# A change to a kernel

A Trainium2 kernel in raw Bass. Each change is traced through the code before it is run; then its result is given, and at the end why.

## The inputs

From the reference program:

~~~python
D_MODEL = 2048
BATCH = 1
SEQ = 256
DEPTH = 1
HEAD_DIM = 128
SB_HEADS = D_MODEL // (2 * HEAD_DIM)
RET_HEADS = D_MODEL // (2 * HEAD_DIM)
SB_WIDTH = SB_HEADS * HEAD_DIM
RET_WIDTH = RET_HEADS * HEAD_DIM
MIX_WIDTH = SB_WIDTH + RET_WIDTH
IN_WIDTH = 4 * SB_WIDTH + 4 * RET_WIDTH
Q_BLOCK = 128
RET_CHUNK = 128
ROPE_BASE = 10000.0
EPS = 1e-6
DEPTH_2 = 2
N_MEM = 256
SC_WIDTH = 1024
SC_KERNEL = 3
SSD_HEADS = 32
SSD_HEAD_DIM = 64
SSD_WIDTH = SSD_HEADS * SSD_HEAD_DIM
SSD_STATE = 128
SSD_GROUPS = 4
SSD_CONV = 4
SSD_CHUNK = 128
SSD_CONV_DIM = SSD_WIDTH + 2 * SSD_GROUPS * SSD_STATE
DT_MIN = 0.001
DT_MAX = 0.1
MLA_HEADS = 16
MLA_Q_RANK = 768
MLA_KV_RANK = 512
MLA_NOPE = 128
MLA_ROPE = 64
MLA_V = 128
MLA_WIDTH = MLA_HEADS * MLA_V
ROPE_THETA = 10000.0
MEM_HEADS = 4
MEM_HEAD_DIM = 128
MEM_WIDTH = MEM_HEADS * MEM_HEAD_DIM
EVEN_SPLITS = (SC_WIDTH, SC_WIDTH, SC_WIDTH, SC_WIDTH,
               SSD_WIDTH, SSD_CONV_DIM, SSD_HEADS, MEM_WIDTH, MEM_WIDTH)
def setup_inputs(seed=0):
    out = dict(first_inputs(seed))
    for name, value in second_inputs(seed + 1).items():
        if name != "x":
            out[name + "_2"] = value
    return out
def setup_inputs(seed=0):
    import zlib
    import numpy as np
    out = dict(_drawn_inputs(seed))
    spreads = {}
    factors = {'norm_gain': 3.391,
     'sb_q_gain': 8.0,
     'sb_k_gain': 8.0,
     'ret_norm_gain': 7.405,
     'mem_norm_w_2': 8.0,
     'ssd_conv_b_2': 7.192,
     'mem_k0_2': 4.096,
     'mem_v0_2': 3.28,
     'norm1_w_2': 6.436,
     'mla_q_norm_w_2': 8.0,
     'mla_kv_norm_w_2': 8.0,
     'mem_k1_2': 3.47,
     'mem_v1_2': 2.791}
    for name, (base, spread) in spreads.items():
        noise = np.random.default_rng([zlib.crc32(name.encode()), seed]).standard_normal(out[name].shape)
        drawn = base * np.exp(spread * noise) if base else spread * noise
        out[name] = __import__('jax').numpy.asarray(drawn.astype(out[name].dtype))
    for name, factor in factors.items():
        out[name] = (out[name] * factor).astype(out[name].dtype)
    return out
~~~

## The kernel

This version passes the check below. Parts that the changes do not touch are left out, as marked.

~~~python
from contextlib import ExitStack, contextmanager
import numpy as np
import concourse.bass as bass
from concourse import mybir
F32 = mybir.dt.float32
F32R = mybir.dt.float32r
I32 = mybir.dt.int32
ALU = mybir.AluOpType
ACT = mybir.ActivationFunctionType
AX = mybir.AxisListType.X
NP = 128
S = 256
KT = 16
HD = 128
D_MODEL = KT * NP
EPS = 1e-6
# ... lines 17 to 27 left out
def layout(*parts):
    at, found = 0, {}
    for name, n in parts:
        found[name] = at
        at += n
    return found, at
VEC, NVEC = layout(("c", 16), ("norm_gain", 16), ("b_ada", 48), ("ret_gain", 8), ("sb_q_gain", 1), ("sb_k_gain", 1),
                   ("mem_norm", 16), ("norm0", 16), ("norm1", 16), ("final_norm", 16), ("q_norm", 6), ("kv_norm", 4),
                   ("sc_w", 24), ("ssd_w", 96), ("ssd_b", 24), ("ssd_norm", 16), ("ssd_d", 16),
                   ("dt_bias", 1), ("a_log", 1))
CON, NCON = layout(("ones", 128), ("ident", 128), ("rot64", 128), ("dup", 128), ("rotdup", 128), ("mask", 384),
                   ("inv_freq", 1))
# ... lines 40 to 46 stand in the diff
ANGLE, C_SQ, C_RS, C_H, ROPE_T = 36, 34, 44, 46, 68
NTILE = 81
BA, BB, BC, BD = range(4)
class Gemm:
    def __init__(self, kt, blocks, src, x, cols=512, ready=None):
        self.chunks, self.blocks, self.src, self.x, self.cols, self.ready = kt // 2, blocks, src, x, cols, ready
        self.body = 1
# ... lines 54 to 58 left out
class Link:
    def __init__(self, eng, sem):
        self.eng, self.sem, self.n = eng, sem, 0
    def __call__(self, ins):
        self.n += 1
        ins.then_inc(self.sem, 1)
        self.eng.wait_ge(self.sem, self.n)
def at(start, n):
    return slice(start, start + n) if isinstance(start, int) else bass.ds(start, n)
@contextmanager
def turns(eng, n):
    if n == 1:
        yield 0
    else:
        with eng.Fori(0, n) as i:
            yield i
def rows2(w, row, col, cols):
    return w[at(row, 2 * NP), at(col, cols)].rearrange("(k p) n -> p k n", p=NP)
def columns(w, col0, cols=512):
    def src(block, chunk):
        return rows2(w, 2 * NP * chunk, col0 + block * cols, cols)
    return src
def build(nc, io):
    with ExitStack() as ctx:
        top = [-(-nc.sbuf_base // 64) * 64]
        def sb(name, shape, dt=F32, place=None):
            size = 4
            for n in shape[1:]:
                size *= n
            if place is None:
                place = top[0]
                top[0] += -(-size // 32) * 32
            assert place + size <= nc.sbuf_usable_end, name
            return nc.alloc_sbuf_tensor_at(name, shape, dt, offset=place)
        def sem(name):
            return ctx.enter_context(nc.semaphore(name))
        raw = sb("raw", [NP, SLOTS, 2, 512])
        w_hi = sb("w_hi", [NP, SLOTS, 2, 512], F32R)
        w_lo = sb("w_lo", [NP, SLOTS, 2, 512], F32R)
        xT = sb("xT", [NP, KT, S])
        kv_place = top[0]
        memkv = sb("memkv", [NP, 16, S])
        hA = sb("hA", [NP, KT, S], F32R)
        lA = sb("lA", [NP, KT, S], F32R)
        p_place = top[0]
        P = sb("P", [NP, NTILE, S])
        W = sb("W", [NP, 2048])
        vec = sb("vec", [NP, NVEC])
# ... lines 107 to 121 stand in the diff
        cqL = sb("cqL", [NP, 6, S], F32R, place=in_p(ZC + 6))
        kvH = sb("kvH", [NP, 4, S], F32R, place=kv_place)
        kvL = sb("kvL", [NP, 4, S], F32R, place=kv_place + 4 * S * 4)
        pos_i = sb("pos_i", [NP, S], I32, place=in_p(ANGLE + 6))
        psG = ctx.enter_context(nc.psum_tensor("psG", [NP, 2 * SETS, 512], F32))
        psH = ctx.enter_context(nc.psum_tensor("psH", [NP, 4, 512], F32))
        def V(name, i=0, n=1):
            return vec[:, at(VEC[name] + i, n)]
        def C(name, n=NP, rows=slice(0, NP)):
            return con[rows, CON[name]:CON[name] + n]
        def C1(name, n=NP):
            return con1[:, CON1[name]:CON1[name] + n]
        def tiles(t, n=1):
            return P[:, at(t, n), :].rearrange("p t s -> p (t s)")
        ones, ident = C("ones"), C("ident")
        raw_loaded = [sem(f"raw_loaded{i}") for i in range(SLOTS)]
# ... lines 138 to 149 stand in the diff
            "cv_acc cv_tap cv_e cv_s cv_done xt xd_done "
            "ss_G ss_gm ss_cb ss_arg ss_exp ss_M ss_y ss_o yb_e yb_y yb_sq yb_ss yb_rs yb_done "
            "ma_s ma_mx ma_p ma_pn ma_t ma_pt ma_o ma_y sc_cv sc_tap sc_e sc_done f2_e f2_y f2_ya f2_hi f2_lo "
            "rp_red rp_tab rk_rot rk_done rq_rot rq_done cn_sq cn_ss cn_rs cn_h cn_hi cn_lo "
            "ml_s ml_mx ml_p ml_pn ml_t ml_pt ml_o ml_y zc_e zc_done f3_y f3_hi f3_lo fin_sq fin_ss fin_rs fin_y"
        ).split()}
        def from_a(k):
            return hA[:, k, :], lA[:, k, :]
        def norm_ready(n):
            return lambda chunk: (q["nm_lo"], 16 * n + 2 * chunk + 2)
        def mem_src(block, chunk):
            return rows2(io["mem_w"], block * (KT * NP) + 2 * NP * chunk, 0, 512)
        h1 = dict(x=from_a, ready=norm_ready(1))
        G_MEM = Gemm(KT, 4, mem_src, from_a, ready=norm_ready(0))
        G_SBQK = Gemm(KT, 4, columns(io["w_in"], 0), **h1)
        G_SBV = Gemm(KT, 2, columns(io["w_in"], 2048), **h1)
        G_RTQK = Gemm(KT, 4, columns(io["w_in"], 4096), **h1)
        G_RTV = Gemm(KT, 2, columns(io["w_in"], 6144), **h1)
        G_SBZ = Gemm(KT, 2, columns(io["w_in"], 3072), **h1)
        G_RTZ = Gemm(KT, 2, columns(io["w_in"], 7168), **h1)
        G_OUT = Gemm(KT, 4, columns(io["w_out"], 0), from_a, ready=lambda c: (q["f1_lo"], c // 2 + 1))
        h2 = dict(x=from_a, ready=norm_ready(2))
        G_DT = Gemm(KT, 1, columns(io["w_in0"], 9216, NP), cols=NP, **h2)
        G_X0 = Gemm(KT, 2, columns(io["w_in0"], 6144), **h2)
        G_X1 = Gemm(KT, 4, columns(io["w_in0"], 7168), **h2)
        G_SZ0 = Gemm(KT, 2, columns(io["w_in0"], 4096), **h2)
        G_SZ1 = Gemm(KT, 2, columns(io["w_in0"], 5120), **h2)
        G_M = Gemm(KT, 2, columns(io["w_in0"], 9248), **h2)
        G_CZ = Gemm(KT, 2, columns(io["w_in0"], 3072), **h2)
        G_CV = Gemm(KT, 2, columns(io["w_in0"], 2048), **h2)
        G_CC = Gemm(KT, 2, columns(io["w_in0"], 1024), **h2)
        G_CB = Gemm(KT, 2, columns(io["w_in0"], 0), **h2)
        def from_ab(k):
            return from_a(k) if k < KT else (hB[:, k - KT, :], lB[:, k - KT, :])
        G_OUT0 = Gemm(28, 4, columns(io["w_out0"], 0), from_ab,
# ... lines 185 to 200 left out
        for before, g in zip(ORDER, ORDER[1:]):
            g.c0, g.b0 = before.c0 + before.blocks * before.chunks, before.b0 + before.blocks
        def landed(eng, g, blocks=None):
            eng.wait_ge(evacuated, g.b0 + (g.blocks if blocks is None else blocks) + SETS)
        def set_of(g, bb):
            return SETS * ((g.b0 + bb) % SETS)
        def load_weights(sp, g):
            with turns(sp, g.bodies) as i:
                for bb in range(g.body):
                    for c in range(g.chunks):
                        n = g.c0 + bb * g.chunks + c
                        per = g.body * g.chunks
                        src = g.src(i * g.body + bb, c)
                        sp.wait_ge(lo_ready, i * per + (n + 1))
# ... lines 215 to 229 left out
        def run_split(eng, split, g, hook=None, then=None, evacuate=None):
            per = g.body * g.chunks
            same = then is not None and then.cols == g.cols
            def turn(i, last):
                for bb in range(g.body):
# ... lines 235 to 243 left out
                    if evacuate:
                        done = g.c0 + (bb + 1) * g.chunks
                        eng.wait_ge(chunk_used, i * per + (done + CREDIT))
# ... lines 247 to 252 left out
        def run_products(pe, g, hook=None):
            per = g.body * g.chunks
            with turns(pe, g.bodies) as i:
                for bb in range(g.body):
                    bank = set_of(g, bb)
                    pe.wait_ge(evacuated, i * g.body + (g.b0 + bb + 1))
                    for c in range(g.chunks):
                        n = g.c0 + bb * g.chunks + c
                        s = n % SLOTS
                        if g.ready:
                            pe.wait_ge(*g.ready(c))
                        pe.wait_ge(lo_ready, i * per + (n + 1 + CREDIT))
                        for kk in range(2):
                            k = 2 * c + kk
                            x_hi, x_lo = g.x(k)
                            for f in range(g.cols // NP):
                                hi, lo = (w[:, s, kk, f * NP:f * NP + NP] for w in (w_hi, w_lo))
                                out = psG[:, bank + f // 2, (f % 2) * S:(f % 2 + 1) * S]
                                end = k == 2 * g.chunks - 1 and (f % 2 == 1 or f == g.cols // NP - 1)
                                nc.tensor.matmul(out, hi, x_hi, start=k == 0 and f % 2 == 0, stop=False)
                                nc.tensor.matmul(out, hi, x_lo, start=False, stop=False)
                                last = nc.tensor.matmul(out, lo, x_hi, start=False, stop=end)
                            if kk == 1:
                                last.then_inc(chunk_used, 1)
                            if hook:
                                hook(i, bb, k)
        def copy_out(tile0, per_block=4, last=None):
            def evacuate(block, bank):
                n = per_block
                out = P[:, at(tile0 + block * n, n), :]
                src = psG[:, bank:bank + 2, :].rearrange("p b (h s) -> p (b h) s", h=2)[:, 0:n, :]
                return nc.scalar.activation(out, src, ACT.Copy)
            return evacuate
        sb_a, sb_qk, sb_vt, sb_z = W[:, 0:1024], W[:, 1024:2048], work1[:, 0:512], work1[:, 512:1280]
        sb_sp, sb_v = work1[:, 1280:2048], work1[:, 1280:1792]
        rt_a, rt_qk, rt_vt, rt_at, rt_d, rt_v = sb_a, sb_qk, sb_vt, sb_z, sb_sp, sb_v
        GATED1 = [(SBQ, SBZ), (SBQ + 4, SBZ + 4), (RTQ, RTZ), (RTQ + 4, RTZ + 4)]
        ss_g, ss_d = W[:, 0:384], W[:, 384:1920].rearrange("p (j s) -> p j s", j=4)
        xdt = tiles(XDT, 16).rearrange("p (b c) -> p b c", b=2)
# ... lines 292 to 297 stand in the diff
            return P[:, SCB:SCB + 2, :] if n < MEM_HEADS else W[:, 512:1024].rearrange("p (b s) -> p b s", b=2)
        def mem_pt(n):
            return P[:, SCB + 2:SCB + 4, :] if n < MEM_HEADS else W[:, 1024:1536].rearrange("p (b s) -> p b s", b=2)
        def mem_tiles(n):
            layer, h = divmod(n, MEM_HEADS)
            return 8 * layer + h, 8 * layer + 4 + h, MQ + h
        def ml_z(k):
            return W[:, 512 + 384 * k:896 + 384 * k]
        def ml_pt(k):
            return W[:, 1280 + 384 * k:1664 + 384 * k]
        def q_tile(n):
            return QT + 3 * (n // 2) + n % 2
        block = ctx.enter_context(nc.Block())
        @block.sync
        def _(sp):
# ... lines 313 to 320 stand in the diff
                sp.dma_start(out[:, 4 * g:4 * g + 4, :], P[:, 4 * g:4 * g + 4, :]).then_inc(stored, 16)
# ... lines 322 to 343 stand in the diff
            pool.wait_ge(q["sb_y"], 4 + 1)
            pool.wait_ge(loaded["con1"], 16)
            landed(pool, G_RTV)
            cos2 = C1("cos", S).unsqueeze(1).broadcast_to([NP, 2, S])
            with turns(pool, 4) as i:
                pool.wait_ge(q["rt_y"], i + 1)
                nc.gpsimd.tensor_copy(rt_v, tiles(i * 2 + RTV, 2)).then_inc(q["rt_v"], 1)
                for part, t in enumerate((RTQ, RTK)):
                    nc.gpsimd.tensor_tensor(rt_a[:, part * 512:part * 512 + 512].rearrange("p (h s) -> p h s", h=2),
                                            P[:, at(i * 2 + t, 2), :], cos2, ALU.mult).then_inc(q["rt_t0"], 1)
            landed(pool, G_OUT0)
            pool.dma_start(pos_i[:, :], io["pos"]).then_inc(loaded["pos"], 16)
            pool.dma_start(C("mask", 384), io["mask_odd"]).then_inc(loaded["mask_odd"], 16)
        @block.scalar
        def _(act):
            f = nc.scalar.activation
# ... lines 360 to 377 stand in the diff
                    if shift is None:
                        f(hA[:, t, :], norm_h(t), ACT.Copy).then_inc(q["nm_hi"], 1)
                    else:
                        f(hA[:, t, :], norm_h(t), ACT.Identity, bias=shift[:, t:t + 1]).then_inc(q["nm_hi"], 1)
            def norm_root(dst, src, width, name, value):
                link(f(dst, src, ACT.Ln, scale=1.0 / width, bias=EPS))
                f(dst, dst, ACT.Exp, scale=-0.5).then_inc(q[name], value)
            def first(g):
                split_first(act, split_hi, g)
# ... lines 387 to 405 stand in the diff
                    act.wait_ge(q["sb_y"], n + 1)
                    f(sb_a[:, 0:512], tiles(n * 2 + SBQ, 2), ACT.Square).then_inc(q["sb_sq"], 1)
                    f(sb_a[:, 512:1024], tiles(n * 2 + SBK, 2), ACT.Square).then_inc(q["sb_sq"], 1)
                if p == 3:
                    act.wait_ge(q["sb_ssq"], n + 1)
                    f(sb_a.rearrange("p (b s) -> p b s", b=2), psH[:, BB:BC + 1, :], ACT.Ln, scale=1.0 / HD,
                      bias=EPS).then_inc(q["sb_ln"], 1)
                    act.wait_ge(q["sb_ln"], n + 1)
                    f(sb_a, sb_a, ACT.Exp, scale=-0.5).then_inc(q["sb_rs"], 1)
                if p == 9:
                    act.wait_ge(q["sb_az"], n + 1)
                    f(sb_sp, sb_sp, ACT.Exp, scale=-1.0).then_inc(q["sb_e"], 1)
                    act.wait_ge(q["sb_e"], n + 1)
                    f(sb_sp, sb_sp, ACT.Ln, bias=1.0).then_inc(q["sb_l"], 1)
                if p == 14:
                    act.wait_ge(q["sb_arg"], n + 1)
                    f(sb_z, sb_z, ACT.Exp).then_inc(q["sb_w"], 1)
            run(G_RTQK, sb_hook, then=G_RTV, evacuate=copy_out(RTQ))
            run(G_RTV, then=G_SBZ, evacuate=copy_out(RTV))
            landed(act, G_RTV)
            act.wait_ge(loaded["con1"], 16)
            def rt_hook(n, p):
                if p == 3:
                    act.wait_ge(q["rt_rot"], n + 1)
                    for h in range(2):
                        f(rt_d[:, h * 384:h * 384 + 384], C1("rel", 384), ACT.Exp,
                          scale=con1[:, CON1["log_gamma"] + 2 * n + h:CON1["log_gamma"] + 2 * n + h + 1]).then_inc(q["rt_D"], 1)
                if p == 11:
                    act.wait_ge(q["rt_xc"], n + 1)
                    f(rt_a[:, 512:1024], rt_a[:, 0:512], ACT.Square).then_inc(q["rt_sq"], 1)
                if p == 13:
                    act.wait_ge(q["rt_var"], n + 1)
                    f(rt_a[:, 512:1024], psH[:, BD, :], ACT.Ln, scale=1.0 / HD, bias=EPS).then_inc(q["rt_ln"], 1)
                    act.wait_ge(q["rt_ln"], n + 1)
                    f(rt_a[:, 512:1024], rt_a[:, 512:1024], ACT.Exp, scale=-0.5).then_inc(q["rt_rs"], 1)
# ... lines 441 to 445 left out
            for g in range(4):
                if g >= 2:
                    act.wait_ge(q["f1_y"], g - 1)
                f(gate_buf(g), tiles(GATED1[g][1], 4), ACT.Exp, scale=-1.0).then_inc(q["f1_e"], 1)
# ... lines 450 to 458 left out
            def dt_hook(bb, p):
                if bb == 0 and p == 3:
# ... lines 461 to 463 left out
                    f(P[0:32, DTP + 1, :], P[0:32, DTP + 1, :], ACT.Ln, bias=1.0).then_inc(q["dt_ln"], 1)
            def conv_hook(v, p):
                if p == 0:
                    act.wait_ge(evacuated, v + (G_X0.b0 + 1 + SETS))
                    act.wait_ge(q["cv_done"], v + 1)
                    for j in range(4):
                        f(P[:, CONV_ACC + j, :], P[:, at(v * 4 + (XS + j), 1), :], ACT.Identity,
                          scale=vec[:, at(v * 16 + (VEC["ssd_w"] + 4 * j + 3), 1)],
                          bias=vec[:, at(v * 4 + (VEC["ssd_b"] + j), 1)]).then_inc(q["cv_acc"], 1)
                if p == 7:
                    act.wait_ge(q["cv_tap"], v * 12 + 12)
                    f(tiles(CONV_E, 4), tiles(CONV_ACC, 4), ACT.Exp, scale=-1.0).then_inc(q["cv_e"], 1)
# ... lines 476 to 480 left out
            def ssd_hook(g, p):
                for half, base in ((0, 0), (1, 7)):
                    n, h0 = 2 * g + half, 8 * g + 4 * half
                    if p == base + 2:
# ... lines 485 to 488 left out
                        for j in range(4):
                            f(ss_d[:, j, 128:256], psH[:, BB + j // 2, (j % 2) * S + 128:(j % 2) * S + 256], ACT.Exp,
                              bias=P[:, SCOL, 64 + h0 + j:65 + h0 + j])
                        diagonal = ss_d.rearrange("p j (c s) -> p j c s", c=3)[:, :, 0::2, :]
                        f(diagonal, diagonal, ACT.Exp).then_inc(q["ss_exp"], 1)
# ... lines 494 to 497 left out
            def yb_hook(g, p):
                if p == 0:
                    act.wait_ge(q["yb_done"], g + 1)
                    f(W[:, 0:1024], tiles(SSZ + 4 * g, 4), ACT.Exp, scale=-1.0).then_inc(q["yb_e"], 1)
                if p == 7:
                    act.wait_ge(q["yb_y"], g + 1)
                    f(W[:, 1024:2048], tiles(XS + 4 * g, 4), ACT.Square).then_inc(q["yb_sq"], 1)
# ... lines 505 to 507 left out
            def mem_hook(n, scores, probs_t, p, at_exp, at_copy):
                if p == at_exp:
                    act.wait_ge(q["ma_mx"], n + 1)
                    for b in range(2):
                        ins = f(mem_p(n)[:, b, :], scores[:, b * S:b * S + S], ACT.Exp, scale=MEM_SCALE,
                                bias=col[:, 4 + b:5 + b], accum_out=col[:, 6 + b:7 + b])
# ... lines 514 to 524 left out
            def sc_hook(v, p):
                if p == 0:
# ... lines 527 to 529 left out
                    for j in range(4):
                        t = 4 * v + j
                        f(W[:, j * S:j * S + S], P[:, SCV + t, :], ACT.Identity,
                          scale=V("sc_w", 3 * t + 2)).then_inc(q["sc_tap"], 1)
                    f(W[:, 1024:2048], tiles(SCZ + 4 * v, 4), ACT.Exp, scale=-1.0).then_inc(q["sc_e"], 1)
# ... lines 535 to 538 left out
            f(W[:, 0:1024], tiles(MZ, 4), ACT.Exp, scale=-1.0).then_inc(q["f2_e"], 1)
# ... lines 540 to 548 left out
            def table_hook(bb, p):
                if bb == 1 and p == 1:
                    act.wait_ge(q["rp_red"], 1)
                    f(W[:, S:2 * S], P[:, ANGLE, :], ACT.Sin)
                    f(W[:, 0:S], P[:, ANGLE + 1, :], ACT.Sin).then_inc(q["rp_tab"], 1)
# ... lines 554 to 558 left out
            def c_norm_hook(bb, p):
                if bb == 0 and p == 0:
                    landed(act, G_C2)
                    f(tiles(C_SQ, 10), tiles(CT, 10), ACT.Square).then_inc(q["cn_sq"], 1)
# ... lines 563 to 577 left out
            def mla_hook(n, j):
# ... lines 579 to 581 left out
                if j == 2 and n < MLA_HEADS:
                    act.wait_ge(q["ml_mx"], n + 1)
                    c = 8 + 4 * (n % 2)
                    f(ml_z(n % 2)[:, 0:128], ml_z(n % 2)[:, 0:128], ACT.Exp, scale=MLA_SCALE,
                      bias=col[:, c:c + 1], accum_out=col[:, c + 2:c + 3])
                    f(ml_z(n % 2)[:, 128:384], ml_z(n % 2)[:, 128:384], ACT.Exp, scale=MLA_SCALE,
                      bias=col[:, c + 1:c + 2], accum_out=col[:, c + 3:c + 4]).then_inc(q["ml_p"], 1)
            def z_exp(b):
# ... lines 590 to 592 left out
                f(zc_e, tiles(ZC + 4 * b, 4), ACT.Exp, scale=-1.0).then_inc(q["zc_e"], 1)
# ... lines 594 to 604 left out
            f(zc_e, tiles(MZ, 4), ACT.Exp, scale=-1.0).then_inc(q["zc_e"], 1)
# ... lines 606 to 612 left out
            for g in range(4):
                landed(act, G_OUT1, g + 1)
                f(tiles(KVT + 4 * g, 4).rearrange("p (t s) -> p t s", t=4), xT[:, 4 * g:4 * g + 4, :],
                  ACT.Square).then_inc(q["fin_sq"], 1)
            act.wait_ge(q["fin_ss"], 1)
            norm_root(W[:, 0:S], psH[:, BA, 0:S], D_MODEL, "fin_rs", 1)
        @block.vector
        def _(dve):
# ... lines 621 to 626 stand in the diff
                dve.wait_ge(q["nm_rs"], n + 1)
                for t in range(KT + 2):
# ... lines 629 to 635 stand in the diff
                        dve.wait_ge(q["nm_hi"], 16 * n + u + 1)
                        if shift is None:
                            v.tensor_tensor(lA[:, u, :], norm_h(u), hA[:, u, :], ALU.subtract).then_inc(q["nm_lo"], 1)
                        else:
                            v.scalar_tensor_tensor(out=lA[:, u, :], in0=norm_h(u), scalar=shift[:, u:u + 1],
                                                   in1=hA[:, u, :], op0=ALU.add, op1=ALU.subtract)\
                             .then_inc(q["nm_lo"], 1)
            def first(g):
                split_first(dve, split_lo, g)
            def run(g, hook=None, then=None, evacuate=None):
                run_split(dve, split_lo, g, hook, then, evacuate)
            def silu_factor(e, z):
                link(v.tensor_scalar(e, e, 1.0, None, ALU.add))
                link(v.reciprocal(e, e))
                link(v.tensor_tensor(e, z, e, ALU.mult))
            def add_to_residual(gate=None):
                def evacuate(b, bank):
                    for j in range(4):
                        out, src = xT[:, at(b * 4 + j, 1), :], psG[:, bank + j // 2, (j % 2) * S:(j % 2 + 1) * S]
                        out = out.rearrange("p t s -> p (t s)")
                        if gate is None:
                            ins = v.tensor_tensor(out, src, out, ALU.add)
                        else:
                            ins = v.scalar_tensor_tensor(out=out, in0=src, scalar=gate[:, at(b * 4 + j, 1)], in1=out,
                                                         op0=ALU.mult, op1=ALU.add)
# ... lines 661 to 682 stand in the diff
            def heads(x, n):
                return x.rearrange("p (h s) -> p h s", h=n)
            def sb_hook(i, bb, p):
                n = i * 2 + bb
                if p == 4:
                    dve.wait_ge(q["sb_ssq"], n + 1)
                    v.tensor_copy(sb_vt, psH[:, BA, :])
                if p == 5:
# ... lines 691 to 693 left out
                    v.scalar_tensor_tensor(out=sb_qk[:, 512:1024], in0=tiles(n * 2 + SBK, 2), scalar=V("sb_k_gain"),
                                           in1=sb_a[:, 512:1024], op0=ALU.mult, op1=ALU.mult).then_inc(q["sb_qk"], 1)
                if p == 8:
                    dve.wait_ge(q["sb_z"], n + 1)
                    v.tensor_tensor(heads(sb_z, 2), psH[:, BB:BC + 1, 0:384], strict2, ALU.add).then_inc(q["sb_zs"], 1)
                    dve.wait_ge(q["sb_zs"], n + 1)
                    v.scalar_tensor_tensor(out=sb_sp, in0=sb_z, scalar=-1.0, in1=sb_z, op0=ALU.mult, op1=ALU.max).then_inc(q["sb_az"], 1)
                if p == 11:
                    dve.wait_ge(q["sb_l"], n + 1)
                    v.scalar_tensor_tensor(out=sb_sp, in0=sb_z, scalar=0.0, in1=sb_sp, op0=ALU.max, op1=ALU.add)\
                     .then_inc(q["sb_sp"], 1)
                if p == 13:
                    dve.wait_ge(q["sb_S"], n + 1)
                    v.tensor_tensor(heads(sb_z, 2), heads(sb_z, 2), psH[:, BA:BD + 1:3, 0:384], ALU.add)\
                     .then_inc(q["sb_arg"], 1)
                if p == 15:
                    dve.wait_ge(q["sb_o"], n + 1)
                    v.tensor_scalar(tiles(n * 2 + SBQ, 2), psH[:, BB, :], 1.0, None, ALU.mult).then_inc(q["sb_y"], 1)
            run(G_RTQK, sb_hook, then=G_RTV)
# ... lines 713 to 715 left out
            def rt_hook(n, p):
                if p == 3:
                    dve.wait_ge(q["rt_rot"], n + 1)
                    v.tensor_tensor(heads(rt_qk[:, 0:512], 2), heads(psH[:, BA, :], 2), sin2, ALU.mult)
# ... lines 720 to 724 left out
                    v.tensor_tensor(rt_qk, rt_qk, rt_a, ALU.add).then_inc(q["rt_qk"], 1)
# ... lines 726 to 731 left out
                if p == 9:
                    dve.wait_ge(q["rt_o"], n + 1)
                    v.tensor_copy(rt_a[:, 0:512], psH[:, BB, :]).then_inc(q["rt_os"], 1)
                if p == 11:
                    dve.wait_ge(q["rt_mu"], n + 1)
                    dve.wait_ge(q["rt_os"], n + 1)
                    v.scalar_tensor_tensor(out=rt_a[:, 0:512], in0=psH[:, BC, :], scalar=-1.0 / HD,
                                           in1=rt_a[:, 0:512], op0=ALU.mult, op1=ALU.add).then_inc(q["rt_xc"], 1)
# ... lines 740 to 766 left out
            def dt_hook(bb, p):
# ... lines 768 to 777 left out
                        link(v.tensor_tensor_scan(cum[:, c * NP:c * NP + NP], C("ones", NP, slice(0, 32)),
                                                  da[:, c * NP:c * NP + NP], 0.0, ALU.mult, ALU.add))
                    v.tensor_scalar(e[:, 0:NP], cum[:, 0:NP], cum[:, NP - 1:NP], -1.0, ALU.subtract, ALU.mult)\
                     .then_inc(q["dt_cum"], 1)
                if bb == 0 and p == 11:
                    dve.wait_ge(q["dt_T"], 1)
                    v.tensor_copy(P[:, SCOL, 0:160], psH[:, BA, 0:160]).then_inc(q["dt_col"], 1)
            def conv_hook(n, p):
                if p in (1, 3, 5):
# ... lines 787 to 791 left out
                    for j in range(4):
                        acc = P[:, CONV_ACC + j, tap:S]
                        src = P[:, at(n * 4 + (XS + j), 1), 0:S - tap].rearrange("p t s -> p (t s)")
                        v.scalar_tensor_tensor(out=acc, in0=src, scalar=V("ssd_w", n * 16 + (4 * j + 3 - tap)), in1=acc,
                                               op0=ALU.mult, op1=ALU.add).then_inc(q["cv_tap"], 1)
                if p == 8:
                    e, acc = tiles(CONV_E, 4), tiles(CONV_ACC, 4)
                    dve.wait_ge(q["cv_e"], n + 1)
                    v.tensor_scalar(e, e, 1.0, None, ALU.add).then_inc(q["cv_s"], 1)
# ... lines 801 to 817 left out
            def ssd_hook(g, p):
                if p == 1:
                    dve.wait_ge(q["ss_G"], g + 1)
                    v.tensor_tensor(ss_g, psH[:, BA, 0:384], C("mask", 384), ALU.mult).then_inc(q["ss_gm"], 1)
# ... lines 822 to 851 left out
            def yb_hook(g, p):
                y = tiles(XS + 4 * g, 4)
                if p == 2:
                    dve.wait_ge(q["yb_e"], g + 1)
                    silu_factor(W[:, 0:1024], tiles(SSZ + 4 * g, 4))
                    v.tensor_tensor(y, y, W[:, 0:1024], ALU.mult).then_inc(q["yb_y"], 1)
# ... lines 858 to 865 left out
            def mem_hook(n, p, at_max, at_norm, at_out):
# ... lines 867 to 878 left out
                if p == at_out:
                    dve.wait_ge(q["ma_o"], n + 1)
                    v.tensor_copy(P[:, qt, :], psH[:, BB, 0:S]).then_inc(q["ma_y"], 1)
# ... lines 882 to 887 left out
            def sc_hook(n, p):
# ... lines 889 to 900 left out
                if p == 6:
# ... lines 902 to 904 left out
                    v.tensor_tensor(z, W[:, 0:1024], W[:, 1024:2048], ALU.mult).then_inc(q["sc_done"], 1)
# ... lines 906 to 928 left out
            def angle_hook(bb, p):
                r, r4, t = (P[:, ANGLE + i, :] for i in range(3))
                if bb == 0 and p == 1:
                    dve.wait_ge(loaded["pos"], 16)
# ... lines 933 to 947 left out
            def c_norm_hook(bb, p):
# ... lines 949 to 951 left out
                if p % 2 == 0 and 1 <= (t := bb * 8 + p // 2 - 3) <= 10:
                    gain = V("q_norm", t - 1) if t <= 6 else V("kv_norm", t - 7)
# ... lines 954 to 968 left out
            def rope_hook(u, bb, p):
                if u == 0 and bb == 0 and p == 1:
# ... lines 971 to 973 left out
                    v.tensor_tensor(P[:, KR, :], t_cos, t_sin, ALU.add).then_inc(q["rk_done"], 1)
                if p == 3:
# ... lines 976 to 980 left out
                    v.tensor_tensor(x, t_cos, t_sin, ALU.add).then_inc(q["rq_done"], 1)
# ... lines 982 to 987 left out
            dve.wait_ge(loaded["mask_odd"], 16)
            def mla_hook(n, j):
# ... lines 990 to 1005 left out
                if j == 3 and n >= 1:
                    dve.wait_ge(q["ml_o"], n)
                    v.tensor_copy(P[:, q_tile(n - 1), :], psH[:, BD, S:2 * S]).then_inc(q["ml_y"], 1)
# ... lines 1009 to 1044 left out
            silu_factor(zc_e, tiles(MZ, 4))
            v.tensor_tensor(tiles(MQ, 4), tiles(MQ, 4), zc_e, ALU.mult).then_inc(q["f3_y"], 1)
            lo_3(3)
            lo_3(4)
            run(G_OUT1, evacuate=add_to_residual())
            dve.wait_ge(q["fin_rs"], 1)
            for t in range(KT):
                v.scalar_tensor_tensor(out=P[:, t, :], in0=xT[:, t, :], scalar=V("final_norm", t), in1=W[:, 0:S],
                                       op0=ALU.mult, op1=ALU.mult).then_inc(q["fin_y"], 1)
        @block.tensor
# ... lines 1055 to 1062 stand in the diff
            def sum_squares(n):
                for g in range(4):
# ... lines 1065 to 1104 stand in the diff
                n = i * 2 + bb
                if p == 2:
                    pe.wait_ge(q["sb_sq"], n * 2 + 2)
                    pe.wait_ge(q["sb_y"], n + 1)
                    mm(psH[:, BB, :], ones, sb_a[:, 0:512], start=True, stop=True)
                    mm(psH[:, BC, :], ones, sb_a[:, 512:1024], start=True, stop=True)
                    pe.wait_ge(q["sb_v"], n + 1)
                    for j in range(4):
                        ins = turn(psH[:, BA, j * NP:j * NP + NP], sb_v[:, j * NP:j * NP + NP])
                    ins.then_inc(q["sb_ssq"], 1)
                if p == 7:
                    pe.wait_ge(q["sb_qk"], n + 1)
                    for h in range(2):
                        qn, kn = sb_qk[:, h * S:h * S + S], sb_qk[:, 512 + h * S:512 + h * S + S]
                        mm(psH[:, BB + h, 0:S], kn[:, H0], qn, start=True, stop=True)
                        ins = mm(psH[:, BB + h, S:384], kn[:, H1], qn[:, H1], start=True, stop=True)
                    ins.then_inc(q["sb_z"], 1)
                if p == 12:
                    pe.wait_ge(q["sb_sp"], n + 1)
                    for h, bank in ((0, BA), (1, BD)):
                        sp = sb_sp[:, h * 384:h * 384 + 384]
                        mm(psH[:, bank, 0:384], C1("neg_tri"), sp, start=True, stop=False)
                        ins = mm(psH[:, bank, H1], C1("neg_ones"), sp[:, S:384], start=False, stop=True)
                    ins.then_inc(q["sb_S"], 1)
                if p == 15:
                    pe.wait_ge(q["sb_w"], n + 1)
                    for h in range(2):
                        w = sb_z[:, h * 384:h * 384 + 384]
                        mm(psH[:, BB, h * S:h * S + S], sb_vt[:, h * S:h * S + NP], w[:, 0:S], start=True, stop=False)
                        ins = mm(psH[:, BB, h * S + NP:h * S + S], sb_vt[:, h * S + NP:h * S + S], w[:, S:384],
                                 start=False, stop=True)
                    ins.then_inc(q["sb_o"], 1)
            run_products(pe, G_RTQK, sb_hook)
            run_products(pe, G_RTV)
            landed(pe, G_RTV)
            pe.wait_ge(q["sb_y"], 4 + 1)
            def rt_hook(n, p):
# ... lines 1142 to 1165 left out
                if p == 10:
                    pe.wait_ge(q["rt_os"], n + 1)
                    mm(psH[:, BC, :], ones, rt_a[:, 0:512], start=True, stop=True).then_inc(q["rt_mu"], 1)
                if p == 12:
                    pe.wait_ge(q["rt_sq"], n + 1)
                    mm(psH[:, BD, :], ones, rt_a[:, 512:1024], start=True, stop=True).then_inc(q["rt_var"], 1)
# ... lines 1172 to 1200 left out
            def ssd_hook(g, p):
                if p == 0:
# ... lines 1203 to 1206 left out
                    mm(psH[:, BA, S:384], B[:, H1], Cm[:, H1], start=True, stop=True).then_inc(q["ss_G"], 1)
# ... lines 1208 to 1304 left out
            def mla_hook(n, j):
                if j == 0 and n < MLA_HEADS:
# ... lines 1307 to 1319 left out
                    mm(psH[:, bank, NP:384], qr[:, H1], kr, start=False, stop=True).then_inc(q["ml_s"], 1)
# ... lines 1321 to 1346 left out
def constants():
# ... lines 1348 to 1364 left out
    con1 = {
# ... lines 1366 to 1379 left out
def kernel(**inputs):
# ... lines 1381 to 1400 left out
    con, con1, mask_odd = constants()
# ... lines 1402 to 1410 left out
    given, io = {}, {}
    for name, x in arrays.items():
        x = np.ascontiguousarray(x)
        given["in_" + name] = x
        io[name] = nc.dram_tensor("in_" + name, x.shape, mybir.dt.from_np(x.dtype), kind="ExternalInput").ap()
    io["out"] = nc.dram_tensor("out_0", (KT * NP, S), F32, kind="ExternalOutput").ap()
# ... lines 1417 to 1419 left out
~~~

## The check

Each version is built for the chip and then run in the instruction-level simulator with its race detector on. The run must end, and the outputs must be finite and agree with the reference within bounds. A version can fail by a data race, a semaphore race, a deadlock, NaN or inf, wrong values, a read of memory that it has not written, or a refusal by the build. The simulator fills memory that was never written with NaN and refuses most reads of bytes that still belong to an earlier tile. The race detector takes semaphore waits and drains, with what follows from them, as order. Queue order serves between TensorE's matmuls and transposes, except in the row-tile case below; on another engine it does not order a compute instruction's write after an earlier compute instruction's read, whatever the distance. It also counts as data races, when nothing orders them, two engines on one PSUM bank and 32-partition quadrant, reads included; two matmuls from different row tiles of one tiling mode into one bank and quadrant; and two Pool instructions in which different Q7 cores both read or both write the same 16 partitions, the cores being counted from each operand's start partition. A wait on an engine's compute instruction covers its earlier compute instructions. Most reads of SBUF or PSUM bytes last written under another tensor's name are refused, padding included.

## Change 1, to the kernel above

~~~diff
--- before.py
+++ after.py
@@ -40,7 +40,8 @@
 CON1, NCON1 = layout(("neg_tri", 128), ("neg_ones", 128), ("rot128", 128), ("strict", 384), ("rel", 384),
                      ("cos", 256), ("sin", 256), ("log_gamma", 8))
 SBQ, SBK, SBV, SBZ, RTQ, RTK, RTV, RTZ = (8 * i for i in range(8))
-ADA_RING, FIRST_CON, FIRST_WORK = 16, 64, 72
+ADA_SUM, ADA_RING, FIRST_CON, FIRST_WORK = 16, 32, 64, 72
+ADA_SLOTS = 4
 SCB, SCC, SCV, SCZ, SSZ, XS, SSB, SSC, MQ, MZ = 0, 8, 16, 24, 32, 48, 64, 68, 72, 76
 XDT, CUM, DTP, CONV_ACC, CONV_E, SCOL = 0, 16, 20, 24, 28, 80
 QT, KVT, CT, ZC, KR = 0, 24, 24, 56, 80
@@ -107,15 +108,15 @@
         con = sb("con", [NP, NCON])
         mod = sb("mod", [NP, 48])
         gs = sb("gs", [NP, KT])
-        silc = sb("silc", [NP, 2, KT])
+        silc = sb("silc", [NP, KT])
         col = sb("col", [NP, 24])
         def in_p(tile):
             return p_place + tile * S * 4
         mem_raw = P[:, 0:KT, :]
-        ada_ring = sb("ada_ring", [NP, 8, 4, 512], place=in_p(ADA_RING))
+        ada_sum = sb("ada_sum", [NP, 2, D_MODEL], place=in_p(ADA_SUM))
+        ada_ring = sb("ada_ring", [NP, ADA_SLOTS, D_MODEL], place=in_p(ADA_RING))
         con1 = sb("con1", [NP, NCON1], place=in_p(FIRST_CON))
         work1 = sb("work1", [NP, 2048], place=in_p(FIRST_WORK))
-        gate_ring = [work1[:, :].rearrange("p (k n) -> p k n", k=4), W[:, :].rearrange("p (k n) -> p k n", k=4)]
         hB = sb("hB", [NP, 12, S], F32R, place=in_p(0))
         lB = sb("lB", [NP, 12, S], F32R, place=in_p(12))
         cqH = sb("cqH", [NP, 6, S], F32R, place=in_p(ZC))
@@ -138,12 +139,11 @@
         hi_ready, lo_ready, chunk_used, evacuated = sem("hi_ready"), sem("lo_ready"), sem("chunk_used"), sem("evacuated")
         CREDIT = SLOTS
         loaded = {n: sem("loaded_" + n) for n in ("mem", "x", "vec", "con", "con1", "pos", "mask_odd")}
-        ada_loaded = [sem(f"ada_loaded{i}") for i in range(8)]
-        gate_loaded = [sem(f"gate_loaded{i}") for i in range(2)]
-        ada_used, gate_used, stored = sem("ada_used"), sem("gate_used"), sem("stored")
+        ada_loaded = [sem(f"ada_loaded{i}") for i in range(ADA_SLOTS)]
+        ada_used, stored = sem("ada_used"), sem("stored")
         act_step, dve_step = sem("act_step"), sem("dve_step")
         q = {n: sem(n) for n in (
-            "silc_e silc_ready nm_sq nm_ss nm_ln nm_rs nm_h nm_hi nm_lo gs_ready mod_read "
+            "silc_e ada_zero ada_cols gate_zero gate_cols nm_sq nm_ss nm_ln nm_rs nm_h nm_hi nm_lo gs_ready mod_read "
             "sb_v sb_sq sb_ssq sb_ln sb_rs sb_qk sb_z sb_zs sb_az sb_e sb_l sb_sp sb_S sb_arg sb_w sb_o sb_y "
             "rt_v rt_t0 rt_rot rt_s rt_qk rt_D rt_z rt_at rt_o rt_os rt_mu rt_xc rt_sq rt_var rt_ln rt_rs rt_y "
             "f1_e f1_y f1_hi f1_lo dt_abs dt_ln dt_cum dt_T dt_col "
@@ -292,6 +292,12 @@
         zc_e = memkv[:, 0:4, :].rearrange("p t s -> p (t s)")
         def gate_buf(g):
             return W[:, (g % 2) * 1024:(g % 2) * 1024 + 1024]
+        def norm_squares(n, g):
+            return (work1 if n == 1 else W)[:, (g % 2) * 1024:(g % 2) * 1024 + 1024]
+        def norm_root_of(n):
+            return W[:, S:2 * S] if n == 1 else W[:, 0:S]
+        def norm_bank(n):
+            return BB if n == 1 else BA
         def norm_h(t):
             return W[:, 1024 + t % 4 * S:1024 + t % 4 * S + S]
         def mem_p(n):
@@ -313,8 +319,11 @@
             sp.dma_start(vec[:, :], io["vec"]).then_inc(loaded["vec"], 16)
             sp.dma_start(mem_raw, io["memT"].rearrange("(t p) s -> p t s", p=NP)).then_inc(loaded["mem"], 16)
             sp.dma_start(con[:, :], io["con"]).then_inc(loaded["con"], 16)
+            sp.dma_start(xT[:, :, :], io["xT"].rearrange("(t p) s -> p t s", p=NP)).then_inc(loaded["x"], 16)
             for g in ORDER:
                 load_weights(sp, g)
+                if g is G_MEM:
+                    sp.dma_start(con1[:, :], io["con1"]).then_inc(loaded["con1"], 16)
             out = io["out"].rearrange("(t p) s -> p t s", p=NP)
             for g in range(4):
                 sp.wait_ge(q["fin_y"], 4 * g + 4)
@@ -322,22 +331,19 @@
             sp.wait_ge(stored, 64)
         @block.gpsimd
         def _(pool):
-            def ada_src(block, m):
-                return io["w_ada"][512 * m:512 * m + 512, at(512 * block, 512)].rearrange("(k p) n -> p k n", p=NP)
-            with turns(pool, 4) as i:
-                for s in range(8):
-                    pool.wait_ge(ada_used, i * 8 + (s + 1))
-                    pool.dma_start(ada_ring[:, s], ada_src(i * 2 + s // 4, s % 4)).then_inc(ada_loaded[s], 16)
-            pool.dma_start(xT[:, :, :], io["xT"].rearrange("(t p) s -> p t s", p=NP)).then_inc(loaded["x"], 16)
-            pool.wait_ge(ada_used, 32 + 8)
-            pool.dma_start(con1[:, :], io["con1"]).then_inc(loaded["con1"], 16)
-            pool.wait_ge(q["nm_lo"], 32)
-            with turns(pool, 4) as i:
-                for m in range(4):
-                    pool.wait_ge(gate_used, i * 4 + (m + 1))
-                    pool.dma_start(gate_ring[m % 2], ada_src(i + 8, m)).then_inc(gate_loaded[m % 2], 16)
+            def ada_chunk(k, part, slot):
+                src = io["w_ada"][at(NP * k, NP), D_MODEL * part:D_MODEL * part + D_MODEL]
+                pool.dma_start(ada_ring[:, slot], src).then_inc(ada_loaded[slot], 16)
+            nc.gpsimd.memset(ada_sum[:, :, :], 0.0).then_inc(q["ada_zero"], 1)
+            with turns(pool, 2 * KT // ADA_SLOTS) as i:
+                for s in range(ADA_SLOTS):
+                    pool.wait_ge(ada_used, i * ADA_SLOTS + (s + 1))
+                    ada_chunk(i * (ADA_SLOTS // 2) + s // 2, s % 2, s)
+            with turns(pool, KT // ADA_SLOTS) as i:
+                for s in range(ADA_SLOTS):
+                    pool.wait_ge(ada_used, i * ADA_SLOTS + (2 * KT + s + 1))
+                    ada_chunk(i * ADA_SLOTS + s, 2, s)
             landed(pool, G_SBV)
-            pool.wait_ge(gate_used, 16 + 2)
             with turns(pool, 4) as i:
                 pool.wait_ge(q["sb_y"], i + 1)
                 nc.gpsimd.tensor_copy(sb_v, tiles(i * 2 + SBV, 2)).then_inc(q["sb_v"], 1)
@@ -360,18 +366,19 @@
             link = Link(act, act_step)
             act.sem_inc(evacuated, SETS)
             def norm(n, src, ready):
-                if n:
+                if n >= 2:
                     act.wait_ge(q["nm_lo"], 16 * n)
                 for g in range(4):
                     ready(g)
                     if g >= 2:
                         act.wait_ge(q["nm_ss"], 4 * n + g - 1)
-                    f(W[:, (g % 2) * 1024:(g % 2) * 1024 + 1024].rearrange("p (t s) -> p t s", t=4),
-                      src[:, 4 * g:4 * g + 4, :], ACT.Square).then_inc(q["nm_sq"], 1)
+                    f(norm_squares(n, g).rearrange("p (t s) -> p t s", t=4), src[:, 4 * g:4 * g + 4, :], ACT.Square)\
+                     .then_inc(q["nm_sq"], 1)
                 act.wait_ge(q["nm_ss"], 4 * n + 4)
-                f(W[:, 0:S], psH[:, BA, 0:S], ACT.Ln, scale=1.0 / D_MODEL, bias=EPS).then_inc(q["nm_ln"], 1)
+                f(norm_root_of(n), psH[:, norm_bank(n), 0:S], ACT.Ln, scale=1.0 / D_MODEL, bias=EPS)\
+                 .then_inc(q["nm_ln"], 1)
                 act.wait_ge(q["nm_ln"], n + 1)
-                f(W[:, 0:S], W[:, 0:S], ACT.Exp, scale=-0.5).then_inc(q["nm_rs"], 1)
+                f(norm_root_of(n), norm_root_of(n), ACT.Exp, scale=-0.5).then_inc(q["nm_rs"], 1)
             def norm_hi(n, shift=None):
                 for t in range(KT):
                     act.wait_ge(q["nm_h"], 16 * n + t + 1)
@@ -387,19 +394,18 @@
             def run(g, hook=None, then=None, evacuate=None):
                 run_split(act, split_hi, g, hook, then, evacuate)
             act.wait_ge(loaded["vec"], 16)
-            f(silc[:, 0, :], V("c", 0, 16), ACT.Exp, scale=-1.0).then_inc(q["silc_e"], 1)
+            f(silc[:, :], V("c", 0, 16), ACT.Exp, scale=-1.0).then_inc(q["silc_e"], 1)
             norm(0, mem_raw, lambda g: act.wait_ge(loaded["mem"], 16))
+            norm(1, xT, lambda g: act.wait_ge(loaded["x"], 16))
             first(G_MEM)
             norm_hi(0)
             run(G_MEM, evacuate=lambda b, bank: f(
                 memkv[:, at(b * 4, 4), :], psG[:, bank:bank + 2, :].rearrange("p b (h s) -> p (b h) s", h=2), ACT.Copy))
             first(G_SBQK)
-            norm(1, xT, lambda g: act.wait_ge(loaded["x"], 16))
             norm_hi(1, mod)
             run(G_SBQK, then=G_SBV, evacuate=copy_out(SBQ))
             run(G_SBV, then=G_RTQK, evacuate=copy_out(SBV))
             landed(act, G_SBV)
-            act.wait_ge(gate_used, 16 + 2)
             def sb_hook(i, bb, p):
                 n = i * 2 + bb
                 if p == 0:
@@ -621,6 +627,7 @@
             v = nc.vector
             link = Link(dve, dve_step)
             dve.sem_inc(lo_ready, CREDIT)
+            dve.sem_inc(ada_used, ADA_SLOTS)
             for name in ("sb_y", "rt_y", "cv_done", "yb_done"):
                 dve.sem_inc(q[name], 1)
             def norm(n, src, gain, shift=None):
@@ -629,7 +636,7 @@
                     if t < KT:
                         if t >= 4:
                             dve.wait_ge(q["nm_lo"], 16 * n + t - 3)
-                        v.scalar_tensor_tensor(out=norm_h(t), in0=src[:, t, :], scalar=gain[:, t:t + 1], in1=W[:, 0:S],
+                        v.scalar_tensor_tensor(out=norm_h(t), in0=src[:, t, :], scalar=gain[:, t:t + 1], in1=norm_root_of(n),
                                                op0=ALU.mult, op1=ALU.mult).then_inc(q["nm_h"], 1)
                     if t >= 2:
                         u = t - 2
@@ -661,22 +668,43 @@
                     return ins
                 return evacuate
             dve.wait_ge(q["silc_e"], 1)
-            silu_factor(silc[:, 0, :], V("c", 0, 16))
-            v.tensor_copy(silc[:, 1, :], silc[:, 0, :]).then_inc(q["silc_ready"], 1)
+            silu_factor(silc[:, :], V("c", 0, 16))
             link(v.tensor_scalar(col[:, 0:1], V("sb_q_gain"), float(HD) ** -0.5, None, ALU.mult))
             norm(0, mem_raw, V("mem_norm", 0, 16))
+            def ada_add(part, k, slot, load, done):
+                dve.wait_ge(ada_loaded[slot], load)
+                dve.wait_ge(ada_used, done)
+                v.scalar_tensor_tensor(out=ada_sum[:, part, :], in0=ada_ring[:, slot, :], scalar=silc[:, at(k, 1)],
+                                       in1=ada_sum[:, part, :], op0=ALU.mult, op1=ALU.add).then_inc(ada_used, 1)
+            def ada_hook(i, bb, p):
+                if p % 2:
+                    n = 8 * bb + p // 2
+                    ada_add(n % 2, i * 8 + n // 2, n % ADA_SLOTS, i * (16 // ADA_SLOTS * 16) + 16 * (n // ADA_SLOTS + 1),
+                            i * 16 + (n - 1 + ADA_SLOTS))
+            dve.wait_ge(q["ada_zero"], 1)
             first(G_MEM)
-            run(G_MEM)
+            run(G_MEM, ada_hook)
             first(G_SBQK)
-            dve.wait_ge(ada_used, 32 + 8)
+            dve.wait_ge(q["ada_cols"], 1)
             link(v.tensor_tensor(mod[:, 0:32], psH[:, BD, 0:32], V("b_ada", 0, 32), ALU.add))
             link(v.scalar_tensor_tensor(out=gs[:, :], in0=mod[:, 16:32], scalar=1.0, in1=V("norm_gain", 0, 16),
                                         op0=ALU.add, op1=ALU.mult))
+            v.memset(ada_sum[:, 0, :], 0.0).then_inc(q["gate_zero"], 1)
             norm(1, xT, gs, mod)
-            run(G_SBQK, then=G_SBV)
-            dve.wait_ge(gate_used, 16 + 2)
+            dve.wait_ge(q["gate_zero"], 1)
+            def gate_add(n, turn):
+                ada_add(0, turn * 4 + n, n % ADA_SLOTS, turn * (4 // ADA_SLOTS * 16) + 16 * (2 * KT // ADA_SLOTS + n // ADA_SLOTS + 1),
+                        turn * 4 + (2 * KT + n + ADA_SLOTS))
+            def gate_hook_1(i, bb, p):
+                if p % 8 == 7:
+                    gate_add(2 * bb + p // 8, i)
+            def gate_hook_2(i, bb, p):
+                if p % 4 == 3:
+                    gate_add(8 + 4 * bb + p // 4, 0)
+            run(G_SBQK, gate_hook_1, then=G_SBV)
+            run(G_SBV, gate_hook_2, then=G_RTQK)
+            dve.wait_ge(q["gate_cols"], 1)
             link(v.tensor_tensor(mod[:, 32:48], psH[:, BD, 32:48], V("b_ada", 32, 16), ALU.add))
-            run(G_SBV, then=G_RTQK)
             landed(dve, G_SBV)
             dve.wait_ge(loaded["con1"], 16)
             strict2 = C1("strict", 384).unsqueeze(1).broadcast_to([NP, 2, 384])
@@ -1055,8 +1083,6 @@
         def _(pe):
             mm = nc.tensor.matmul
             pe.sem_inc(chunk_used, CREDIT)
-            pe.sem_inc(ada_used, 8)
-            pe.sem_inc(gate_used, 2)
             H0, H1 = slice(0, NP), slice(NP, S)
             def turn(out, x, n=NP):
                 return nc.tensor.transpose(out, x, ident[0:n, 0:n])
@@ -1065,40 +1091,26 @@
                     pe.wait_ge(q["nm_sq"], 4 * n + g + 1)
                     for j in range(4):
                         t = 4 * g + j
-                        ins = mm(psH[:, BA, 0:S], ones, W[:, (g % 2) * 1024 + j * S:(g % 2) * 1024 + j * S + S],
+                        ins = mm(psH[:, norm_bank(n), 0:S], ones, norm_squares(n, g)[:, j * S:j * S + S],
                                  start=t == 0, stop=t == KT - 1)
                     ins.then_inc(q["nm_ss"], 1)
-            def ada_products(chunk_of, column, m):
-                for kk in range(4):
-                    for j in range(4):
-                        ins = mm(psH[:, BD, at(column + j, 1)], chunk_of[:, kk, j * NP:j * NP + NP],
-                                 silc[:, 1, 4 * m + kk:4 * m + kk + 1], start=m == 0 and kk == 0 and j == 0,
-                                 stop=m == 3 and kk == 3 and j == 3)
-                return ins
-            def ada_hook(i, bb, p):
-                if p % 4 == 3:
-                    m = p // 4
-                    s = 4 * bb + m
-                    pe.wait_ge(ada_loaded[s], i * 16 + 16)
-                    ada_products(ada_ring[:, s], (i * 2 + bb) * 4, m).then_inc(ada_used, 1)
+            def ada_columns(parts, column, name):
+                for part in range(parts):
+                    for t in range(KT):
+                        ins = mm(psH[:, BD, column + part * KT + t:column + part * KT + t + 1],
+                                 ada_sum[:, part, t * NP:t * NP + NP], ones[:, 0:1], start=part == 0 and t == 0,
+                                 stop=part == parts - 1 and t == KT - 1)
+                ins.then_inc(q[name], 1)
             pe.wait_ge(loaded["con"], 16)
             sum_squares(0)
-            pe.wait_ge(q["silc_ready"], 1)
-            run_products(pe, G_MEM, ada_hook)
-            with turns(pe, 2) as i:
-                for bb in range(2):
-                    for m in range(4):
-                        s = 4 * bb + m
-                        pe.wait_ge(ada_loaded[s], i * 16 + 48)
-                        ada_products(ada_ring[:, s], i * 8 + (16 + 4 * bb), m).then_inc(ada_used, 1)
             sum_squares(1)
-            def gate_hook(i, bb, p):
-                if p % 4 == 3:
-                    m = p // 4
-                    pe.wait_ge(gate_loaded[m % 2], (i * 2 + bb) * 32 + 16 * (m // 2 + 1))
-                    ada_products(gate_ring[m % 2], (i * 2 + bb) * 4 + 32, m).then_inc(gate_used, 1)
-            run_products(pe, G_SBQK, gate_hook)
+            run_products(pe, G_MEM)
+            pe.wait_ge(ada_used, 2 * KT + ADA_SLOTS)
+            ada_columns(2, 0, "ada_cols")
+            run_products(pe, G_SBQK)
             run_products(pe, G_SBV)
+            pe.wait_ge(ada_used, 3 * KT + ADA_SLOTS)
+            ada_columns(1, 2 * KT, "gate_cols")
             landed(pe, G_SBV)
             pe.wait_ge(loaded["con1"], 16)
             def sb_hook(i, bb, p):
~~~

### Trace

1. The diff, in order:
   - Layout: `ADA_SUM=16`, `ADA_RING=32`, `ADA_SLOTS=4`.
   - Buffers: `silc` shrinks to [NP, KT]. `ada_sum` [NP,2,2048] is placed in P and `ada_ring` becomes four rows of 2048. `gate_ring` goes.
   - Semaphores: four `ada_loaded`, one `ada_used`, and new `ada_zero`, `ada_cols`, `gate_zero`, `gate_cols`.
   - Norm helpers: norm 1 squares into `work1`, its root is W[256:512] and its bank is BB.
   - Sync: xT and con1 loads move here.
   - Pool: memset of `ada_sum`, then 32 + 16 row loads.
   - Scalar: norm 1 moves ahead of `first(G_MEM)`, and the gate wait goes.
   - Vector: `ada_add` with hooks in G_MEM, G_SBQK and G_SBV, plus two mod updates.
   - Tensor: ada products are replaced by `ada_columns` in BD.

2. Places in P, with one tile = 1024 bytes per partition. `ada_sum` takes 2·2048·4 = 16 KiB, tiles 16..31, with part 0 on 16..23 and part 1 on 24..31. `ada_ring` takes 32 KiB, tiles 32..63. `con1` has 1672 columns, 6688 bytes, tiles 64..70. `work1` is 72..79 and `mem_raw` is 0..15. At allocation these do not overlap each other.

3. Does the first ada phase count correctly? The initial `dve.sem_inc(ada_used, 4)` lets pool's waits 1..4 pass for the first four loads. In trip i = 0, n = 0: part 0, k = 0, slot 0, load 16, done 3. For n = 1: part 1, done 4. For n = 2: part 0, done 5, which means add 0 has finished, the previous add on that part. For n = 15: k 7, slot 3, load 64. In trip 1, n = 0: k 8, load 80, done 19, which is adds 0..14 and includes the last add on part 0. Pool's load for trip i = 1, slot 0 waits for 5, after add 0. The total is 36, and PE waits for 2·16+4 = 36. The counts agree, and each load semaphore has one load in flight.

4. Gate counts. In G_SBQK, turn 0, n = 0: slot 0, load 16·9 = 144. Eight earlier loads per slot give 128, so the ninth is 144. Done is 36, full completion of the previous add, needed because one part is used throughout. Turn 1, n = 3: k 7, load 16+144 = 160, done 43. In G_SBV, n = 8: load 16·11 = 176, done 44. For n = 15: load 192, done 51. PE waits for 52. The rows and counts are right.

5. Is the first sum read before it is cleared for gates? `ada_columns(2, ...)` increments `ada_cols`. DVE waits for that, and only then does `v.memset(ada_sum[:, 0, :], 0.0)` run. The first gate add follows `dve.wait_ge(q["gate_zero"], 1)`. Pool's first memset is awaited through `ada_zero`. This closes.

6. Does moving norm 1 earlier collide with norm 0? Norm 1 squares lie in `work1`. Its root at W[256:512] overlaps norm 0 squares, but ACT has waited for `nm_ss` 4 and later 8, so PE's reads are complete. Norm 0's root W[0:256] and the `norm_h` area from W[1024] are apart. PE sums norm 1 in BB and ACT reads norm 0's sum from BA, different banks. `norm_hi(1)` overwrites hA after ACT's G_MEM evacuations, which wait for `chunk_used`. The xT load is awaited. No collision.

7. PSUM columns: BD columns 0..31 start once with `start` at the first column, and each later column is clear and overwrites. The DVE read of them precedes the gate adds, and the PE gate group waits for 52. The Trainium skill's PSUM page says a starting matmul clears written-bits over the whole bank and quadrants, not data, and the columns are disjoint. This is sound.

8. Who else uses tiles 16..23 while the gate sum lives there? `SBQ, SBK, SBV = 0, 8, 16`. ACT runs `run(G_SBQK, ..., evacuate=copy_out(SBQ))`: blocks 0..3 write tiles 0..3, 4..7, 8..11 and 12..15, all clear of the sum. Then `run(G_SBV, then=G_RTQK, evacuate=copy_out(SBV))` has `out = P[:, at(tile0 + block * n, n), :]`. Block 0 writes tiles 16..19 and block 1 writes 20..23. That is exactly `ada_sum` part 0.

9. Is the gate sum finished by then? `gate_hook_2` adds n = 8..11 during G_SBV's block 0 and n = 12..15 during block 1, each reading and writing all 2048 columns of part 0. After that PE's `ada_columns(1, 2 * KT, ...)` reads part 0. So the sum is live across both copy-outs. In the old version the gate chunks were in `work1` and W, with the products in PSUM, so those tiles were free.

10. Does anything order the two engines? Before block 0's copy-out ACT waits only for `chunk_used` of block 0. That proves PE consumed the chunks and therefore that DVE's `lo_ready` for them had arrived. Weights are split ahead into SLOTS slots, so those splits precede the late hooks; the split lines themselves are left out. DVE's adds at p = 11 and p = 15 signal only `ada_used`, for which ACT never waits. In the other direction, the adds wait for `ada_loaded` and `ada_used`, neither from ACT. The block 1 copy-out and PE's gate reads are likewise linked by neither `ada_used` nor an ACT wait on `gate_cols`; the removed `act.wait_ge(gate_used, 16 + 2)` has no successor, and PE's `landed` comes after the column products. So ACT's write to tiles 16..19 meets DVE's read and write unordered.

11. Other consequences: a copied V block overwrites part of the partial sums, and a later add overwrites V. The next add after the copy-out would also read bytes last written under the name P, which is the refusal type. That read comes after the unordered copy-out itself, so the race is met first if it is judged as accesses happen.

12. Forecast: counts, norm move and PSUM use hold. The fault is the overlap of `ada_sum[:, 0]` with the SBV tiles during G_SBV. It is present on every schedule. The unordered ACT write against the DVE accumulation ranks first, the foreign-name read second, wrong values third.

Verdict before the run: it fails with a data race (chance of passing: 3 in 100).

### Result

The version read memory that it had not written, or went out of bounds.

~~~text
RuntimeError: Attempt to read data for sbuf tensor ada_sum_64 (id: 21) accessed memory that's potentially conflicting with
  - P_56 (line 93, 
~~~

## Trying a fix

Step 8 found it, and step 11 the refusal. The message's `ada_sum_64` is the gate sum's name and `P_56` that of the V copy-out over tiles 16..23; the message is cut after line 93. The gate sum needs a free home: part 1, tiles 24..31, is idle once `ada_cols` fires.

~~~diff
--- before.py
+++ after.py
@@ -690,9 +690,9 @@
             link(v.scalar_tensor_tensor(out=gs[:, :], in0=mod[:, 16:32], scalar=1.0, in1=V("norm_gain", 0, 16),
                                         op0=ALU.add, op1=ALU.mult))
-            v.memset(ada_sum[:, 0, :], 0.0).then_inc(q["gate_zero"], 1)
+            v.memset(ada_sum[:, 1, :], 0.0).then_inc(q["gate_zero"], 1)
             norm(1, xT, gs, mod)
             dve.wait_ge(q["gate_zero"], 1)
             def gate_add(n, turn):
-                ada_add(0, turn * 4 + n, n % ADA_SLOTS, turn * (4 // ADA_SLOTS * 16) + 16 * (2 * KT // ADA_SLOTS + n // ADA_SLOTS + 1),
+                ada_add(1, turn * 4 + n, n % ADA_SLOTS, turn * (4 // ADA_SLOTS * 16) + 16 * (2 * KT // ADA_SLOTS + n // ADA_SLOTS + 1),
                         turn * 4 + (2 * KT + n + ADA_SLOTS))
             def gate_hook_1(i, bb, p):
@@ -1096,9 +1096,9 @@
                     ins.then_inc(q["nm_ss"], 1)
             def ada_columns(parts, column, name):
-                for part in range(parts):
+                for part in parts:
                     for t in range(KT):
                         ins = mm(psH[:, BD, column + part * KT + t:column + part * KT + t + 1],
-                                 ada_sum[:, part, t * NP:t * NP + NP], ones[:, 0:1], start=part == 0 and t == 0,
-                                 stop=part == parts - 1 and t == KT - 1)
+                                 ada_sum[:, part, t * NP:t * NP + NP], ones[:, 0:1], start=part == parts[0] and t == 0,
+                                 stop=part == parts[-1] and t == KT - 1)
                 ins.then_inc(q[name], 1)
             pe.wait_ge(loaded["con"], 16)
@@ -1107,9 +1107,9 @@
             run_products(pe, G_MEM)
             pe.wait_ge(ada_used, 2 * KT + ADA_SLOTS)
-            ada_columns(2, 0, "ada_cols")
+            ada_columns(range(2), 0, "ada_cols")
             run_products(pe, G_SBQK)
             run_products(pe, G_SBV)
             pe.wait_ge(ada_used, 3 * KT + ADA_SLOTS)
-            ada_columns(1, 2 * KT, "gate_cols")
+            ada_columns(range(1, 2), KT, "gate_cols")
             landed(pe, G_SBV)
             pe.wait_ge(loaded["con1"], 16)
~~~

The V copy-outs fill tiles 16..23 only, so part 1 stays untouched until `SBZ`, whose products follow PE's gate reads. Column `KT + 1 * KT` is still 32, and `start` still falls on the group's first matmul. No count changes. `RTQ` overwrites the ring only after PE has waited for 52 on `ada_used`. What remains is a hidden fault in the left-out split lines or in the norm move; neither looks likely. Chance of passing: 88 in 100.

The patched version passed the check.

The run confirms that a gate sum in part 1, tiles 24..31, passes the check; the patched version was not run on a chip. The patch cures the fault by giving the gate sum tiles that the V copy-outs do not write; the two are still live at the same time. It adds no wait and keeps the row sums, the adds inside G_SBV and the moved norm. No run tested the hunks one by one.

## Why change 1 failed

Most reads of a tensor placed over tiles of `P` are refused unless its bytes were last written under its own name. The rule is the check's own: it refuses most reads of bytes last written under another tensor's name. The gate's adds and its `ada_columns` read all 2048 columns of part 0, and the message shows that a read under the name `ada_sum` met bytes written under the name `P`. Among the printed lines only the V copy-outs write those tiles by that name while the gate sum is live.

Before the change the old ring also covered tiles 16..23, but the tensor engine had used up its chunks before the G_SBQK products, and the gate products were summed in PSUM.

A chip would be harmed: the code makes V values replace partial sums, and later adds replace V. No run on a chip shows it.

The trace in hindsight. Steps 8 and 9 reached the real overlap. The weak point is the ranking: step 11 says "the race is met first if it is judged as accesses happen", and step 12 put the race first. Nothing printed supports that order of reports. The refusal needs only that a full-width add or a column read comes after a V copy-out, so a missing wait was not needed for the failure. The race argued in step 10 remains likely but was not reported, and which adds it touches depends on the left-out split lines. The patched version lacks it, since part 1 is outside the `SBV` tiles.

The counts of steps 3 and 4 hold when recounted.

No step checked the ring's tiles 32..63 against `copy_out(RTQ)`. They are safe: the tensor engine waits for `ada_used` 52 before the G_RTQK products, and the scalar copy-out waits for `chunk_used`.

To carry over. When a scratch tensor is laid over tiles of a large buffer, list every write to those tiles by the large buffer's name while the scratch is live. If a read under the scratch name must follow such a write, with its bytes not written again under the scratch name in between, forecast the refused read ahead of a possible race that has not been met before it.
